# A change to a kernel

A Trainium2 kernel in Tile. Each change is traced through the code before it is run; then its result is given, and at the end why.

## The inputs

From the reference program:

~~~python
D_MODEL = 1024
BATCH = 1
SEQ = 512
DEPTH = 1
N_HEADS_A = 8
HEAD_DIM = 64
N_KV_GROUPS = 2
Q_PER_GROUP = N_HEADS_A // N_KV_GROUPS
D_ATTN = N_HEADS_A * HEAD_DIM
D_KV = N_KV_GROUPS * HEAD_DIM
CMP_BLOCK = 32
CMP_STRIDE = 16
CMP_HIDDEN = 256
SLC_BLOCK = 64
N_SELECT = 16
N_LOCAL = 2
WINDOW = 512
Q_CHUNK = 128
ATTN_SCALE = HEAD_DIM ** -0.5
NEG = -1e30
FORCE_SCORE = 1e4
D_RNN = D_MODEL
N_RNN_BLOCKS = 16
RNN_BLOCK = D_RNN // N_RNN_BLOCKS
CONV_WIDTH = 4
LRU_C = 8.0
D_FF = 4 * D_MODEL
EPS = 1e-6
IN_SIZES = (D_ATTN, D_KV, D_KV, D_KV, D_KV, D_KV, D_KV, N_HEADS_A * 3, D_RNN, D_RNN, D_MODEL, D_MODEL)
IN_SPLITS = tuple(int(v) for v in np.cumsum(IN_SIZES)[:-1])
D_IN = int(sum(IN_SIZES))
kernel_name = "hybrid_nsa_rglru_gated_block"
~~~

The reference program's inputs, by name, type and shape:

~~~text
x: float32 [1, 512, 1024]
norm1_w: float32 [1, 1024]
w_in: float32 [1, 1024, 5400]
cmp_pos_k: float32 [1, 32, 64]
cmp_pos_v: float32 [1, 32, 64]
cmp_k_w1: float32 [1, 2048, 256]
cmp_k_w2: float32 [1, 256, 64]
cmp_v_w1: float32 [1, 2048, 256]
cmp_v_w2: float32 [1, 256, 64]
conv_w: float32 [1, 4, 1024]
conv_b: float32 [1, 1024]
lru_w_a: float32 [1, 16, 64, 64]
lru_b_a: float32 [1, 1024]
lru_w_i: float32 [1, 16, 64, 64]
lru_b_i: float32 [1, 1024]
lru_lambda: float32 [1, 1024]
w_up_attn: float32 [1, 512, 1024]
w_up_rnn: float32 [1, 1024, 1024]
w_out: float32 [1, 1024, 1024]
norm2_w: float32 [1, 1024]
mlp_w1: float32 [1, 1024, 4096]
mlp_w2: float32 [1, 4096, 1024]
final_norm_w: float32 [1024]
~~~

## The kernel

This version passes the check below. Parts that the changes do not touch are left out, as marked.

~~~python
from contextlib import ExitStack
import concourse.bass as bass
import concourse.tile as tile
from concourse import mybir
from concourse._compat import with_exitstack
F32 = mybir.dt.float32
F32R = mybir.dt.float32r
BF16 = mybir.dt.bfloat16
NW = 10
AF = mybir.ActivationFunctionType
OP = mybir.AluOpType
AX = mybir.AxisListType
P = 128
S = 512
D = 1024
KD = D // P
NH = 8
NG = 2
DH = 64
NT = S // P
NCB = 32
EPS = 1e-6
ASC = DH ** -0.5
NEG = -1e30
FT = 32
CDF = 1
NTMP = 13
NWARM = 10
DMA_AHEAD = 5
CONV_AHEAD = 2
AV_LAG = 2
PORD = (1, 5, 6, 2, 7, 4, 3)
PLAST = (1, 5, 6, 2, 7, 4, 3)
SDVE = (15, 103)
PW = (1, 5, 6, 2, 7, 4, 3)
UORD = (0, 4, 1, 5, 2, 6, 3, 7)
WLO = "dd" * 14
HSEQ = "0PP1PP2PP3P"
TD = 2
QL = 6
YPOOL = (0,)
ML = 6
HLO = "dd"
ELO = "dd" * 7
LLO = "dd" * 14
PARTS = 2
MID = "kvgccccSTgcccc"
EAHEAD = (0, 0)
HPT = "mm"
HQD = 4
KPD = 3
XSTEP = 2
XN = 3
SCT = "av"
CDEL = 0
GSTEP = (2,) * 16
VEC = {}
_o = 0
for _n, _w in (("n1", 8), ("n2", 8), ("cw", 32), ("cb", 8), ("ba", 8), ("bi", 8), ("lam", 8)):
    VEC[_n] = (_o, _o + _w)
    _o += _w
NVEC = _o
RORDER = [(0, 0)] + [x for c in range(1, 8) for x in ((0, c), (1, c - 1))] + [(1, 7)]
@with_exitstack
def kernel_body(ctx: ExitStack, tc: tile.TileContext, a, out: bass.AP):
    nc = tc.nc
    pe, act, dve, pool, sp = nc.tensor, nc.scalar, nc.vector, nc.gpsimd, nc.sync
    const = ctx.enter_context(tc.tile_pool(name="const", bufs=1))
    ring = ctx.enter_context(tc.tile_pool(name="ring", bufs=1))
    wpool = ctx.enter_context(tc.tile_pool(name="wpool", bufs=3))
    tmp = ctx.enter_context(tc.tile_pool(name="tmp", bufs=NTMP))
    small = ctx.enter_context(tc.tile_pool(name="small", bufs=4))
    psum = ctx.enter_context(tc.tile_pool(name="psum", bufs=2, space=bass.MemoryType.PSUM))
    ctx.enter_context(tc.manual_schedule(engines={nc.tensor.engine, nc.sync.engine}))
    early = tc.manual_schedule(engines={pe.engine, sp.engine, act.engine, dve.engine, pool.engine})
    early.__enter__()
    def f(x):
        return x.bitcast(F32)
    RING = {"X": 16, "A": 8, "B": 8, "R": 16, "T": 8}
    def rt(tag, name, dt=F32):
        return ring.tile([P, S], dt, name=name, tag=tag, bufs=RING[tag])
    def tt(name, shape=None, dt=F32):
        return tmp.tile(shape or [P, S], dt, name=name, tag="tmp")
    def wt(name, dt=F32R):
        return wpool.tile([P, 1024], dt, name=name, tag="w", bufs=NW)
    def pt(tag, name, shape=None):
        return psum.tile(shape or [P, S], F32, name=name, tag=tag)
    def st(name, shape):
        return small.tile(shape, F32, name=name)
    warm = const.tile([P, S], BF16, name="warm")
    dve.memset(warm, 0.0)
    tiny = const.tile([P, 1], F32, name="tiny")
    dve.memset(tiny, 0.0)
    act.activation(tiny, tiny, AF.Exp)
    wps = pt("av", "warm_ps")
    for _ in range(NWARM):
        pe.matmul(wps, lhsT=warm[:, 0:P], rhs=warm, start=True, stop=True)
    vec = const.tile([P, NVEC], F32, name="vec")
    sp.dma_start(vec, a["vec"])
    def v(n, c, k=1):
        o = VEC[n][0] + c * k
        return vec[:, o:o + k]
    jobs = []
    hw = set()
    def job(src, n=1024, lo="dd", hi="aa", by="sw"):
        if by == "hw":
            hw.add(len(jobs))
        jobs.append((src, n, lo + hi))
    for t in range(4):
        job(None)
    job(a["wz"][0], by="hw")
    job(a["wz"][1], by="hw")
    VK = ((0, 3), (3, 6), (6, 8))
    for k0, k1 in VK:
        job(a["wv"][:, k0 * 280:k1 * 280], (k1 - k0) * 280, by="hw")
    job(a["wz"][2])
    job(a["wz"][3])
    for t in range(20, 36):
        job(a["wz"][t])
    tail = [a["wz"][4 + 2 * c + kind] for kind, c in RORDER] + [a["wua"][n] for n in range(4)]
    for w in tail:
        job(w)
    for j in UORD:
        job(a["wur"][j])
    WHEAD = len(jobs)
    for n, p in enumerate(PW):
        for u in range(2):
            jobs.append((("w", p, u), 1024, WLO[4 * n + 2 * u:][:2] + "aa"))
    CH = [[2 * n, 2 * n + 1] for n in range(6)] + [[12, 13, 14, 15]]
    NC = len(CH)
    CH = dict(enumerate(CH), w=[100, 101, 102, 103])
# ... lines 132 to 137 left out
    LHEAD = len(jobs) + len(units) - 14
# ... lines 139 to 145 left out
    raws, convs = {}, {}
    nxt = {"dma": 0, "conv": 0, "use": 0}
    def load(n):
        src, w, _ = jobs[n]
        if n in hw:
            raws[n] = const.tile([P, 1024], F32, name="vraw", tag="big", bufs=2) if n > 5 else wt("wraw", F32)
            sp.dma_start(raws[n][:, :w], src)
        else:
            raws[n] = wt("whi")
            pool.dma_start(raws[n][:, :w], src)
    def conv(n):
        src, w, _ = jobs[n]
        if n in hw:
            hi, lo = wt("whi"), wt("wlo")
            q = w // 2
            for m in range(2):
                sl = slice(m * q, (m + 1) * q)
                act.copy(hi[:, sl], raws[n][:, sl])
                pump(1, lambda sl=sl: dve.tensor_tensor(
                    lo[:, sl], raws[n][:, sl], f(hi[:, sl]), op=OP.subtract))
            pump(0)
        else:
            hi, lo = raws[n], wt("wlo")
            act.activation(lo[:, :w], f(hi[:, :w]), AF.Copy, scale=-1.0)
            pool.dma_start(lo[:, :w], src, accum_op=OP.add)
        convs[n] = (hi, lo)
        done.add(n)
    done = set()
    def dma_to(i):
        while nxt["dma"] <= min(i, len(jobs) - 1):
            n = nxt["dma"]
            src, w, _ = jobs[n]
            if n >= 4 and not isinstance(src, tuple):
                if n not in raws:
                    load(n)
                nxt["dma"] += 1
                continue
            if isinstance(src, tuple):
                if src[0] == NC - 1 and PLAST.index(src[1]) == 2 and nxt["use"] <= LHEAD:
                    break
                if src[0] == "w" and PW.index(src[1]) == 2 and nxt["use"] <= WHEAD:
                    break
                p_dma(*src)
                nxt["dma"] += 1
                continue
# ... lines 191 to 198 left out
            nxt["dma"] += 1
    def split(hi, lo, src, eng="d", he="a"):
        if he == "a":
            act.copy(hi, src)
        else:
            dve.tensor_copy(hi, src)
        (pool if eng == "p" else dve).tensor_tensor(lo, src, f(hi), op=OP.subtract)
    def conv_to(i, parts=1):
        while nxt["conv"] <= min(i, len(jobs) - 1):
            n = nxt["conv"]
            src, w, eng = jobs[n]
            dma_to(n)
            if not isinstance(src, tuple):
                if n not in done:
                    conv(n)
            else:
                hi = wt("whi")
                lo = wt("wlo")
                q = -(-w // (2 * parts)) * 2
                for m in range(parts):
                    sl = slice(m * q, min(w, (m + 1) * q))
                    if isinstance(jobs[n][0], tuple):
                        fn = lambda hi=hi, lo=lo, sl=sl, n=n, eng=eng, m=m: p_conv(jobs[n][0], m, hi[:, sl], lo[:, sl], eng[m])
                    else:
                        fn = lambda hi=hi, lo=lo, sl=sl, n=n, eng=eng, m=m: split(hi[:, sl], lo[:, sl], raws[n][:, sl], eng[m % 2], eng[2 + m % 2])
                    if m == 0:
                        fn()
                    else:
                        defer(m, fn)
                convs[n] = (hi, lo)
            nxt["conv"] += 1
    RPOS = {0: [(0, 0)], 1: [(0, 1)], 2: [(1, 1)], 3: [(1, 0)]}
    RW = {0: [(0, 0)], 1: [(0, 1)], 2: [(1, 1), (1, 0)]}
    if PW[1] == 2:
        RW = {0: [(0, 0)], 1: [(1, 0)], 2: [(0, 1), (1, 1)]}
    RLAST = {0: [(0, 0)], 1: [(0, 1)], 2: [(1, 1), (1, 0)]}
    BUSE = {1: (0, 0), 5: (0, 0), 6: (0, 0), 7: (0, 1), 2: (1, 0), 4: (0, 0), 3: (1, 1)}
    PREP = {5: ((0, 0), (0, 1), (0, 0)), 6: ((0, 0), (1, 1), (0, 0)), 7: ((0, 1), (1, 1), (0, 1)),
            4: ((0, 0), (1, 0), (0, 0))}
    AFTER = {1: (5,), 5: (6, 7), 6: (4,)}
    braw = {}
    def p_dma(n, prod, u):
# ... lines 241 to 243 left out
        if n == "w":
            if pos == 2 and u == 0:
                for x, y in RW[2][::-1] if RW[2][0] == (1, 1) else RW[2]:
                    for pr in CH[n]:
# ... lines 248 to 256 left out
        for x, y in (RLAST if last else RPOS).get(pos, ()):
            for pr in prs:
                r = rt("R" if last and x else "B", f"braw{pr}_{x}{y}")
                sp.dma_start(r, a["w2"][pr * 2 + x, y])
                braw[pr, x, y] = r
    def p_conv(key, m, hi, lo, eng):
        n, prod, u = key
        pr = CH[n][2 * u + m]
        split(hi, lo, braw[(pr,) + BUSE[prod]], eng)
        for nx in AFTER.get(prod, ()):
            o, i0, i1 = (braw[(pr,) + k] for k in PREP[nx])
            pool.tensor_tensor(o, i0, i1, op=OP.subtract)
    def wnext():
        i = nxt["use"]
        nxt["use"] += 1
        if ahead[0]:
            conv_to(i)
            dma_to(i + ahead[0])
            conv_to(i + ahead[1], PARTS)
        return convs.pop(i) if i in convs else raws[i]
    lanes = []
    late = []
    def pump(n, fn=None):
        if fn:
            late.append(fn)
        while len(late) > n:
            late.pop(0)()
# ... lines 284 to 287 left out
    def defer(n, fn):
        deferred.append((slot[0] + n, fn))
    def tick():
        slot[0] += 1
        due = [x for x in deferred if x[0] <= slot[0]]
        deferred[:] = [x for x in deferred if x[0] > slot[0]]
        for _, fn in due:
            fn()
        for ln in list(lanes):
            if next(ln, "end") == "end":
                lanes.remove(ln)
    def drain():
        while lanes or deferred:
            tick()
# ... lines 302 to 304 left out
    for i in range(NT):
        for c in range(2):
            xq[i, c] = tt(f"xq{i}{c}")
            sp.dma_start(xq[i, c], a["xt"][i, c])
    posr = const.tile([P, 2, 16], F32, name="posr")
    sp.dma_start(posr, a["pos"])
    craw = []
    def c_load():
        t = const.tile([P, 1024], F32, name=f"craw{len(craw)}", tag="big", bufs=2)
        sp.dma_start(t, a["cw1"][len(craw)])
        craw.append(t)
    ones = const.tile([P, P], F32, name="ones")
    dve.memset(ones, 1.0)
    ident = const.tile([P, P], F32, name="ident")
    pool.affine_select(ident, ones, pattern=[[-1, P]], compare_op=OP.is_equal, fill=0.0,
                       base=0, channel_multiplier=1)
    mhalf = const.tile([P, NT], F32, name="mhalf")
    dve.memset(mhalf, -0.5)
    def ss_pow(ps, nt, name, r):
        ms = st(name + "_ms", [P, nt])
        dve.tensor_tensor(ms, ps[:, :, 0], ps[:, :, 1], op=OP.add)
        dve.tensor_scalar(ms, ms, 1.0 / D, EPS, op0=OP.mult, op1=OP.add)
        pool.tensor_tensor(r, ms, mhalf[:, :nt], op=OP.pow)
        return r
    def ss_bcast(r, nt, name):
        pb = pt("av", name + "_b", [P, nt * P])
        for i in range(nt):
            pe.matmul(pb[:, i * P:(i + 1) * P], lhsT=r[:, i:i + 1].to_broadcast([P, P]), rhs=ident,
                      start=(i == 0), stop=True, skip_group_check=True)
        return pb
    o1 = tt("o1", [P, NT, NCB])
    pool.memset(o1, 1.0)
    m01 = const.tile([P, NT, NCB], F32, name="m01")
    pool.affine_select(m01, o1, pattern=[[P, NT], [-16, NCB]], compare_op=OP.is_ge, fill=0.0,
                       base=-31, channel_multiplier=1)
    mneg = const.tile([P, NT, NCB], F32, name="mneg")
    tri = const.tile([P, P], BF16, name="tri")
    pool.affine_select(tri, warm[:, 0:P], pattern=[[-1, P]], compare_op=OP.is_ge, fill=NEG,
                       base=0, channel_multiplier=1)
    identb = const.tile([P, P], BF16, name="identb")
    uc = const.tile([P, 8], F32, name="uc")
    ac = const.tile([P, 8], F32, name="ac")
    hb = const.tile([P, 16], F32, name="hb")
# ... lines 348 to 373 left out
    sel = const.tile([P, DH], F32, name="sel")
    pool.tensor_tensor(sel, ident[:, 0:DH], ident[:, DH:P], op=OP.add)
    consts = constants()
    ssq1 = const.tile([P, NT, 2], F32, name="ssq1")
    qps = [pt("mm", "q0"), pt("mm", "q1"), pt("s", "q2"), pt("s", "q3")]
    rb = const.tile([P, S], F32, name="rb")
    xwh, xwl, wq = [], [], []
    for k in range(KD):
        if k % 2 == 0:
# ... lines 383 to 385 left out
            nxt["use"] += 1
            nxt["conv"] += 1
        hs = slice((k % 2) * S, (k % 2 + 1) * S)
        xh = rt("R", f"xwh{k}", F32R)
        xl = rt("R", f"xwl{k}", F32R)
        act.copy(wh2[:, hs], raw[:, hs])
        act.activation(xh, xT[k], AF.Identity, scale=v("n1", k))
        dve.tensor_tensor(wl2[:, hs], raw[:, hs], f(wh2[:, hs]), op=OP.subtract)
        dve.scalar_tensor_tensor(xl, xT[k], v("n1", k), f(xh), op0=OP.mult, op1=OP.subtract)
        xwh.append(xh)
        xwl.append(xl)
        wq.append((wh2[:, hs], wl2[:, hs]))
        next(consts, None)
    for i in range(NT):
        for c in range(2):
            act.activation(xq[i, c], xq[i, c], AF.Square, accum_out=ssq1[:, i, c:c + 1])
    rc = const.tile([P, NT], F32, name="rc")
    rch = const.tile([P, NT], F32, name="rch")
    for k in range(KD):
        for t in range(3):
            for j in range(4):
                cs = slice(j * P, (j + 1) * P)
                l_, r_ = ((wq[k][0], xwh[k]), (wq[k][1], xwh[k]), (wq[k][0], xwl[k]))[t]
                pe.matmul(qps[j], lhsT=l_[:, cs], rhs=r_, start=(k == 0 and t == 0),
                          stop=(k == KD - 1 and t == 2))
        if k == 5:
            conv(4)
            rs_ = ss_pow(ssq1, NT, "n1", rc)
            dve.tensor_scalar(rch, rc, 0.5, None, op0=OP.mult)
        if k == 5:
            conv(5)
        if k == 6:
            rb_ps = ss_bcast(rs_, NT, "n1")
            act.copy(rb, rb_ps)
            conv(6)
            conv(7)
            load(9)
            load(8)
            c_load()
        if k == 1:
            load(4)
            load(5)
            load(6)
            load(7)
    nxt["use"], nxt["conv"] = 4, max(4, nxt["conv"])
    xnh, xnl = [], []
    for k in range(KD):
        xnh.append(rt("X", f"xnh{k}", F32R))
        xnl.append(rt("X", f"xnl{k}", F32R))
    def xn_part(k0, k1):
        for k in range(k0, k1):
            x32 = tt("x32")
            dve.scalar_tensor_tensor(x32, xT[k], v("n1", k), rb, op0=OP.mult, op1=OP.mult)
            act.copy(xnh[k], x32)
            pump(1, lambda k=k, x32=x32: dve.tensor_tensor(xnl[k], x32, f(xnh[k]), op=OP.subtract))
    qs = [rt("A", f"qs{h}", F32R) for h in range(NH)]
    def q_evac(j):
        q32 = tt("q32")
        dve.tensor_tensor(q32, qps[j], rb, op=OP.mult)
        e, o = qs[2 * j], qs[2 * j + 1]
        act.copy(e[0:64], q32[0:64])
        act.copy(o[64:128], q32[64:128])
        def lo():
            dve.tensor_tensor(e[64:128], q32[0:64], f(e[0:64]), op=OP.subtract)
            dve.tensor_tensor(o[0:64], q32[64:128], f(o[64:128]), op=OP.subtract)
        pump(1, lo)
    def unit_mm(ps, w, ah, al, ks, first=True, last=True, sl=slice(0, S), o=0, ticks=True):
        wh, wl = w
        n = len(ks)
        for i, k in enumerate(ks):
            c = slice(o + i * P, o + (i + 1) * P)
            pe.matmul(ps, lhsT=wh[:, c], rhs=ah[k][:, sl], start=(first and i == 0), stop=False)
            pe.matmul(ps, lhsT=wl[:, c], rhs=ah[k][:, sl], start=False, stop=False)
            pe.matmul(ps, lhsT=wh[:, c], rhs=al[k][:, sl], start=False, stop=(last and i == n - 1))
            if ticks and i % step[0] == step[0] - 1 and i < n - 1:
                tick()
    def full_unit(ah, al, name, evac, tag="mm"):
        w = wnext()
        ps = pt(tag, name)
        unit_mm(ps, w, ah, al, range(KD))
        evac(ps)
        tick()
    def z_unit(name, evac, tag="mm"):
        full_unit(xnh, xnl, name, evac, tag)
    def xw_unit(name, evac, tag):
        full_unit(xwh, xwl, name, evac, tag)
    kh, kl = {}, {}
    def k_evac(ps, br):
        k32 = tt("k32")
        dve.tensor_tensor(k32, ps, rb, op=OP.mult)
        for g in range(NG):
            rs, ro = slice(g * 64, g * 64 + 64), slice(64 - g * 64, 128 - g * 64)
            h = rt("B", f"kh{br}{g}", F32R)
            l = rt("B", f"kl{br}{g}", F32R)
            act.copy(h[rs], k32[rs])
            kh[br, g], kl[br, g] = h, l
        def lo():
            for g in range(NG):
                rs, ro = slice(g * 64, g * 64 + 64), slice(64 - g * 64, 128 - g * 64)
                h, l = kh[br, g], kl[br, g]
                dve.tensor_tensor(l[rs], k32[rs], f(h[rs]), op=OP.subtract)
                act.copy(h[ro], k32[rs])
                act.copy(l[ro], f(l[rs]))
        pump(1, lo)
    for j in range(4):
        q_evac(j)
    conv(9)
    load(10)
    xn_part(0, 3)
    conv(10)
    xw_unit("k0", lambda ps: k_evac(ps, 0), "t")
    conv(8)
    c_load()
    load(11)
    xn_part(3, 8)
    conv(11)
    pump(0)
    xw_unit("k1", lambda ps: k_evac(ps, 1), "t")
    vs = [const.tile([P, 2, NG, P], F32R, name=f"vs{i}", tag="vs", bufs=NT) for i in range(NT)]
    gt = const.tile([P, NT, 24], F32, name="gt")
    vps = [pt("mm", "v0"), pt("mm", "v1"), pt("s", "v2"), pt("s", "v3")]
    for k0, k1 in VK:
        wh, wl = wnext()
        for k in range(k0, k1):
            ws = slice((k - k0) * 280, (k - k0 + 1) * 280)
            for i in range(NT):
                isl = slice(i * P, (i + 1) * P)
                o_ = vps[i][:, :280]
                pe.matmul(o_, lhsT=xwh[k][:, isl], rhs=wh[:, ws], start=(k == 0), stop=False)
                pe.matmul(o_, lhsT=xwh[k][:, isl], rhs=wl[:, ws], start=False, stop=False)
                pe.matmul(o_, lhsT=xwl[k][:, isl], rhs=wh[:, ws], start=False, stop=(k == KD - 1))
        tick()
    for i in (2, 3, 0, 1):
        pv = vps[i][:, 0:256].rearrange("p (b g d) -> p b g d", b=2, g=NG)
        act.activation(vs[i][:, :, :, 0:64], pv, AF.Copy, scale=rc[:, i:i + 1])
        act.activation(gt[:, i, :], vps[i][:, 256:280], AF.Tanh, scale=rch[:, i:i + 1])
        for b in range(2):
            dve.scalar_tensor_tensor(vs[i][:, b, :, 64:128], pv[:, b], rc[:, i:i + 1], f(vs[i][:, b, :, 0:64]),
                                     op0=OP.mult, op1=OP.subtract)
        dve.tensor_scalar(gt[:, i, :], gt[:, i, :], 0.5, 0.5, op0=OP.mult, op1=OP.add)
    cw2k = const.tile([P, 2, P], F32, name="cw2k")
    sp.dma_start(cw2k, a["cw2k"])
    cw2v = const.tile([P, 2, DH], F32, name="cw2v")
    sp.dma_start(cw2v, a["cw2v"])
    kcd = const.tile([P, NG, 2, NCB], F32R, name="kcd")
    vcs = const.tile([2 * NCB, NG, P], F32R, name="vcs")
    ready = {}
    def gelu_t(x, t):
        act.activation(t, x, AF.Square)
        dve.tensor_scalar(t, t, 0.044715, 1.0, op0=OP.mult, op1=OP.add)
        dve.tensor_tensor(t, t, x, op=OP.mult)
        act.activation(t, t, AF.Tanh, scale=0.7978845608028654)
    def big(name, shape, dt=F32):
        return const.tile(shape, dt, name=name, tag="big", bufs=2)
    tc_ = {}
    tg_ = {}
    def t_evac(ps, w):
        for c in range(4):
            t = ring.tile([P, 4, 2, DH], F32R, name=f"tc{c}", tag="T", bufs=8)
            tv = t.rearrange("p j l (g n) -> p l g j n", g=NG)
            for g in range(NG):
                act.copy(tv[:, 0, g, :, NCB - 1], posr[:, w, c * 4:c * 4 + 4])
                dve.tensor_tensor(tv[:, 1, g, :, NCB - 1], posr[:, w, c * 4:c * 4 + 4],
                                  f(tv[:, 0, g, :, NCB - 1]), op=OP.subtract)
            tc_[w, c] = t
            tg_[w, c] = tv
        def part(c):
            m, s0 = c // 2, (c % 2) * 8
            for g in range(NG):
                pv = ps[g * 64:g * 64 + 64].rearrange("p (n s) -> p n s", s=16)
                for hf in range(2):
                    hs = slice(hf * 64, hf * 64 + 64)
                    src = pv[:, m:m + NCB - 1, s0 + hf:s0 + hf + 7:2]
                    h, l = (tg_[w, c][hs, x, g, :, 0:NCB - 1].rearrange("p j n -> p n j") for x in range(2))
                    act.copy(h, src)
                    pump(2, lambda l=l, h=h, src=src: dve.tensor_tensor(l, src, f(h), op=OP.subtract))
        for c in range(4):
            part(c)
    def cmp_finish(hp, w):
        hs = tt("hs", [P, 2 * P])
        act.copy(hs, hp)
        for _ in range(HQD):
            yield
        hq = pt("t", "hq", [P, 2, NG, NCB])
        for hf in range(2):
            pe.matmul(hq[:, hf].rearrange("p g n -> p (g n)"), lhsT=hs[:, hf * P:hf * P + P], rhs=sel,
                      start=(hf == 0), stop=True, skip_group_check=True)
        hx = tt("hx", [P, 2, NG, NCB])
        t1 = tt("ht1", [P, 2, NG, NCB])
        act.copy(t1, hq)
        for hf in range(2):
            dve.tensor_scalar(hx[:, hf], t1[:, hf], t1[:, hf, 0, NCB - 1:NCB], None, op0=OP.add)
        yield
        act.activation(t1, hx, AF.Square)
        dve.tensor_scalar(t1, t1, 0.044715, 1.0, op0=OP.mult, op1=OP.add)
        dve.tensor_tensor(t1, t1, hx, op=OP.mult)
        yield
        act.activation(t1, t1, AF.Tanh, scale=0.7978845608028654)
        dve.tensor_scalar(t1, t1, 0.5, 0.5, op0=OP.mult, op1=OP.add)
        dve.tensor_tensor(hx, hx, t1, op=OP.mult)
        for _ in range(KPD):
            yield
        if w == 0:
            kp = pt("t", "kp", [P, NG * NCB])
            for hf in range(2):
                pe.matmul(kp, lhsT=cw2k[:, hf, :], rhs=hx[:, hf].rearrange("p g n -> p (g n)"),
                          start=(hf == 0), stop=(hf == 1))
            kpv = kp.rearrange("p (g n) -> p g n", g=NG)
            act.copy(kcd[:, :, 0], kpv)
            dve.tensor_tensor(kcd[:, :, 1], kpv, f(kcd[:, :, 0]), op=OP.subtract)
        else:
            vp = pt("t", "vp", [NCB, NG, DH])
            for g in range(NG):
                for hf in range(2):
                    pe.matmul(vp[:, g, :], lhsT=hx[:, hf, g, :], rhs=cw2v[:, hf, :],
                              start=(g == 0 and hf == 0), stop=(hf == 1), skip_group_check=True)
            for m in range(2):
                rs = slice(m * NCB, (m + 1) * NCB)
                act.copy(vcs[rs, :, 0:64], vp)
                dve.tensor_tensor(vcs[rs, :, 64:128], vp, f(vcs[0:NCB, :, 0:64]), op=OP.subtract)
        yield
        ready["c", w] = True
    def cmp_units():
        for w in range(2):
            hp = pt(HPT, f"hid{w}", [P, 2 * P])
            for c in range(4):
                ws = cconv.pop(0)
                for jj in range(4):
                    for m in range(2):
                        pe.matmul(hp, lhsT=tc_[w, c][:, jj].rearrange("p l n -> p (l n)"),
                                  rhs=ws[m][:, jj * 256:jj * 256 + 256],
                                  start=(c == 0 and jj == 0 and m == 0), stop=(c == 3 and jj == 3 and m == 1))
                if c == 3:
                    lanes.append(cmp_finish(hp, w))
                yield
    ath = [rt("T", f"ath{k}", F32R) for k in range(4)]
    atl = [rt("T", f"atl{k}", F32R) for k in range(4)]
    def av_evac(av, g, i):
        up = tt("up", [64, S])
        act.copy(up, av[64:128])
        a32 = tt("a32", [P, 2, P])
        avv = av[0:64].rearrange("p (j e t) -> p j e t", j=2, e=2)
        upv = up.rearrange("p (j e t) -> p j e t", j=2, e=2)
        for e in range(2):
            dve.tensor_tensor(a32[e * 64:(e + 1) * 64], avv[:, :, e, :], upv[:, :, e, :], op=OP.add)
        def fin():
            for j in range(2):
                c = g * 2 + j
                cs = slice(i * P, (i + 1) * P)
                act.copy(ath[c][:, cs], a32[:, j, :])
                dve.tensor_tensor(atl[c][:, cs], a32[:, j, :], f(ath[c][:, cs]), op=OP.subtract)
        defer(1, fin)
    pcs = {}
    def cmp_probs(i):
        while ("c", 0) not in ready:
            yield
        for _ in range(CDEL):
            yield
        sc = pt(SCT, "sc", [P, NH, 2, NCB])
        for h in range(NH):
            g = h // 4
            pe.matmul(sc[:, h], lhsT=qs[h][:, i * P:(i + 1) * P], rhs=kcd[:, g],
                      start=(h == 0), stop=True, skip_group_check=True)
        pc = small.tile([P, NH, NCB], F32, name="pc", bufs=1)
        dve.scalar_tensor_tensor(pc, sc[:, :, 1], ASC, mneg[:, i, None, :].to_broadcast([P, NH, NCB]),
                                 op0=OP.mult, op1=OP.add)
        dve.scalar_tensor_tensor(pc, sc[:, :, 0], ASC, pc, op0=OP.mult, op1=OP.add)
        mx = st("cmx", [P, NH])
        dve.tensor_reduce(mx, pc, op=OP.max, axis=AX.X)
        dve.tensor_tensor(pc, pc, mx[:, :, None].to_broadcast([P, NH, NCB]), op=OP.subtract)
        yield
        act.activation(pc, pc, AF.Exp)
        yield
        dve.tensor_tensor(pc, pc, m01[:, i, None, :].to_broadcast([P, NH, NCB]), op=OP.mult)
        sm = st("csm", [P, NH])
        dve.tensor_reduce(sm, pc, op=OP.add, axis=AX.X)
        dve.tensor_scalar(sm, sm, 1e-20, None, op0=OP.max)
        dve.reciprocal(sm, sm)
        dve.tensor_tensor(sm, sm, gt[:, i, 0:24:3], op=OP.mult)
        dve.tensor_tensor(pc, pc, sm[:, :, None].to_broadcast([P, NH, NCB]), op=OP.mult)
        yield
        pcs[i] = pc
    items = [(i, g, br) for i in range(NT) for g in range(NG) for br in range(2)]
    probs = {}
    def s_lane():
        for n, (i, g, br) in enumerate(items):
# ... lines 672 to 679 left out
            per = S // nk if i < 2 else 1
            if i >= 2 and n % 2:
                store = [big("pr", [P, 2, 512]) for _ in range(2)]
                heads = [store[r // 2][:, r % 2, 0:nk] for r in range(4)]
            else:
                store = [tt("pr", [P, per, nk]) for _ in range(4 // per)]
                heads = [store[r // per][:, r % per, :] for r in range(4)]
            for h0 in range(0, 4, hpb):
# ... lines 688 to 695 left out
                pe.matmul(sb[:, :, i * P:nk], lhsT=identb, rhs=tri[:, None, :].to_broadcast([P, hpb, P]),
                          start=False, stop=True, skip_group_check=True)
                hsl = slice(h0, h0 + hpb)
                dve.tensor_reduce(mx[:, hsl], sb, op=OP.max, axis=AX.X)
                dve.tensor_scalar(nb[:, hsl], mx[:, hsl], -ASC, None, op0=OP.mult)
                def exps(h0=h0, sb=sb, heads=heads, nb=nb, sm=sm, hpb=hpb):
                    for r in range(hpb):
                        c = slice(h0 + r, h0 + r + 1)
                        act.activation(heads[h0 + r], sb[:, r, :], AF.Exp, bias=nb[:, c], scale=ASC,
                                       accum_out=sm[:, c])
# ... lines 706 to 708 left out
                    def fin(n=n, i=i, g=g, br=br, sm=sm, heads=heads):
                        rr = st("rr", [P, 4])
                        dve.tensor_scalar(rr, sm, 1e-20, None, op0=OP.max)
                        dve.reciprocal(rr, rr)
                        dve.tensor_tensor(rr, rr, gt[:, i, g * 12 + br + 1:g * 12 + br + 11:3], op=OP.mult)
                        for r in range(4):
                            dve.tensor_scalar(heads[r], heads[r], rr[:, r:r + 1], None, op0=OP.mult)
                        probs[n] = heads
                    defer(2, fin)
                yield
        ready["s", 0] = True
    def tr_step(src, rows, w_, av, first, last, fin=None):
        tp = pt("t", "tp", [rows, 4, P])
        for r in range(4):
            pe.transpose(tp[:, r, :], src(r), ident)
        tpv = tp.rearrange("p r t -> p (r t)")
        if rows == P:
            th = tt("th", [rows, S], F32R)
            tl = tt("tl", [rows, S], F32R)
            split(th, tl, tpv)
            parts = (th, tl)
        else:
            th = tt("th", [2 * rows, S], F32R)
            act.copy(th[0:rows], tpv)
            dve.tensor_tensor(th[rows:2 * rows], tpv, f(th[0:rows]), op=OP.subtract)
            parts = (th,)
        def mm():
            for m, t in enumerate(parts):
                pe.matmul(av, lhsT=w_, rhs=t, start=(first and m == 0), stop=(last and m == len(parts) - 1))
            if fin:
                fin()
        defer(AV_LAG, mm)
    def tr_lane():
        for n, (i, g, br) in enumerate(items):
            while n not in probs:
                yield
            for _ in range(1 if n else TD):
                yield
            if br == 0:
                av = pt("av", "av")
            if g == 0 and br == 0:
                lanes.append(cmp_probs(i))
            heads = probs.pop(n)
            for kb in range(i + 1):
                tr_step(lambda r: heads[r][:, kb * P:(kb + 1) * P], P, vs[kb][:, br, g, :], av,
                        br == 0 and kb == 0, False)
                if kb == i:
                    ready["tr", n] = True
                yield
            if br == 1:
                while i not in pcs or ("c", 1) not in ready:
                    yield
                tr_step(lambda r: pcs[i][:, g * 4 + r, :], NCB, vcs[:, g, :], av, False, True,
                        lambda av=av, g=g, i=i: av_evac(av, g, i))
                yield
    tga, tgb = [], []
    def gate_evac(n, ps):
        t = rt("R", f"tg{n}")
        act.activation(t, ps, AF.Tanh, scale=0.5)
        (tga if n < 8 else tgb).append(t)
    cconv = []
    def c_split():
        n = c_split.n
        if n == 8:
            return
        c_split.n += 1
        hi, lo = wt("chi"), wt("clo")
        for m in range(2):
            sl = slice(m * S, (m + 1) * S)
            act.copy(hi[:, sl], craw[n][:, sl])
            pump(1, lambda sl=sl: dve.tensor_tensor(lo[:, sl], craw[n][:, sl], f(hi[:, sl]), op=OP.subtract))
        cconv.append((hi, lo))
        if len(craw) < 8:
            c_load()
    c_split.n = 0
    cmp = cmp_units()
    ng = 0
    extra = {"k": lambda: (c_split(), c_split(), load(12)), "v": lambda: (conv(12), c_split()), "g": c_split}
    for x in MID + "g" * (16 - MID.count("g")):
        if ng < 1 and x in extra:
            extra[x]()
        if x == "c":
            next(cmp)
            c_split()
            if len(craw) > 5 and 13 not in raws:
                load(13)
            if len(craw) > 6 and 13 not in done:
                conv(13)
            tick()
        elif x == "T":
            pump(0)
            early.__exit__(None, None, None)
            ahead[:] = DMA_AHEAD, CONV_AHEAD
            lanes.append(tr_lane())
        elif x == "S":
            lanes.append(s_lane())
        elif x == "k":
            z_unit("kc", lambda ps: t_evac(ps, 0), "av")
        elif x == "v":
            z_unit("vc", lambda ps: t_evac(ps, 1), "av")
        else:
            step[0] = GSTEP[ng]
            z_unit(f"g{ng}", lambda ps, n=ng: gate_evac(n, ps))
            ng += 1
    while ("s", 0) not in ready:
        tick()
    ahead[:] = DMA_AHEAD, CONV_AHEAD
    step[0] = XSTEP
    xc, gg = {}, {}
    def xr_evac(c, ps):
        x = rt("A", f"xc{c}")
        act.activation(x, ps, AF.Identity, scale=v("cw", c * 4 + 3), bias=v("cb", c))
        for sft in (1, 2, 3):
            dve.scalar_tensor_tensor(x[:, sft:], ps[:, :S - sft], v("cw", c * 4 + 3 - sft), x[:, sft:],
                                     op0=OP.mult, op1=OP.add)
        xc[c] = x
    def gr_evac(c, ps):
        x = rt("B", f"gr{c}")
        act.copy(x, ps)
        t = tt("gt1")
        act.activation(t, x, AF.Square)
        dve.tensor_scalar(t, t, 0.044715, 1.0, op0=OP.mult, op1=OP.add)
        def g1():
            dve.tensor_tensor(t, t, x, op=OP.mult)
            act.activation(t, t, AF.Tanh, scale=0.7978845608028654)
        def g2():
            dve.scalar_tensor_tensor(x, t, 1.0, x, op0=OP.add, op1=OP.mult)
            gg[c] = x
        defer(1, g1)
        defer(2, g2)
    lru = {}
    def lru_lane():
        while ("tr", len(items) - 1) not in ready:
            yield
        for c in range(KD):
            if c % 4 == 0:
                h = big("lwh", [P, 1024], F32R)
                l = big("lwl", [P, 1024], F32R)
                for q in range(2):
                    qsl = slice(q * 512, q * 512 + 512)
                    raw = tt("lwraw", [P, 512])
                    sp.dma_start(raw, a["lw"][c // 4][:, qsl])
                    split(h[:, qsl], l[:, qsl], raw)
                    yield
            while c not in xc:
                yield
            xh = tt("xch", dt=F32R)
            xl = tt("xcl", dt=F32R)
            split(xh, xl, xc[c])
            for _ in range(4):
                yield
            tr = tt("lt")
            if c < 4:
                ti = tt("lti")
            else:
                ti = const.tile([P, S], F32, name=f"lti{c}", tag="vs", bufs=NT)
            for w, t in ((0, tr), (1, ti)):
                cs = slice(((c % 4) * 2 + w) * P, ((c % 4) * 2 + w + 1) * P)
                ps = pt("s", f"lg{w}")
                pe.matmul(ps, lhsT=h[:, cs], rhs=xh, start=True, stop=False)
# ... lines 869 to 871 left out
            def p1(c=c, tr=tr, ti=ti):
                dve.scalar_tensor_tensor(xc[c], ti, 1.0, xc[c], op0=OP.add, op1=OP.mult)
                act.activation(ti, tr, AF.Exp, scale=ac[:, c:c + 1], bias=ac[:, c:c + 1])
                act.activation(tr, tr, AF.Tanh, scale=uc[:, c:c + 1], bias=uc[:, c:c + 1])
            def p2(c=c, tr=tr, ti=ti):
                dve.tensor_scalar(tr, tr, 1e-30, None, op0=OP.max)
                dve.scalar_tensor_tensor(xc[c], ti, 1.0, xc[c], op0=OP.add, op1=OP.mult)
                lru[c] = (ti, tr)
# ... lines 880 to 882 left out
            if c % 4 == 3:
                while c not in lru or c not in gg:
                    yield
                lanes.append(scan_lane(range(c - 3, c + 1)))
    rn = {}
    rnh, rnl = [None] * 8, [None] * 8
    def rn_split(c):
        rnh[c] = rt("X", f"rnh{c}", F32R)
        rnl[c] = rt("X", f"rnl{c}", F32R)
        act.activation(rnh[c], rn[c], AF.Copy, scale=0.25)
        dve.scalar_tensor_tensor(rnl[c], rn[c], 0.25, f(rnh[c]), op0=OP.mult, op1=OP.subtract)
    def scan_lane(cs):
        for c in cs:
# ... lines 896 to 908 left out
    for n, (kind, c) in enumerate(RORDER):
        if n == XN:
            step[0] = 3
        if kind:
            z_unit(f"gr{c}", lambda ps: gr_evac(c, ps))
        else:
            z_unit(f"xr{c}", lambda ps: xr_evac(c, ps))
    def rn_lane():
        for c in range(4):
            rn_split(c)
            yield
# ... lines 920 to 930 left out
    def combos(p, x, h, tags=("X", "X", "A")):
        e, q = hp_, hf32
        if x == 0:
            t = const.tile([P, S], F32R, name=f"ha{p}", tag="vs", bufs=NT)
            split(t[:, 0:256], t[:, 256:512], h[:, 0:256])
            sb = tt("sb")
            pool.tensor_tensor(sb[:, 0:256], h[:, 0:256], h[:, 256:512], op=OP.subtract)
            q[p] = (h, sb)
            e[p, 1] = (t[:, 0:256], t[:, 256:512])
# ... lines 940 to 944 left out
        e[p, 4] = (hh[:, 256:512], hl[:, 256:512])
        sa = tt("sa")
        en = dve if p in SDVE else pool
        en.tensor_tensor(sa[:, 0:256], h0[:, 256:512], h[:, 256:512], op=OP.add)
        en.tensor_tensor(sa[:, 256:512], sa[:, 0:256], h0[:, 0:256], op=OP.subtract)
        en.tensor_tensor(sb[:, 256:512], h[:, 0:256], sa[:, 256:512], op=OP.subtract)
        def fin():
            for t, tag, pr in ((sa, tags[1], (5, 6)), (sb, tags[2], (7, 3))):
                sh, sl = rt(tag, f"sh{p}", F32R), rt(tag, f"sl{p}", F32R)
                split(sh, sl, t)
                for m in range(2):
                    ms = slice(m * 256, (m + 1) * 256)
                    e[p, pr[m]] = (sh[:, ms], sl[:, ms])
        if CDF:
# ... lines 959 to 961 left out
    def ur_evac(j, ps):
        dve.scalar_tensor_tensor(tgb[j], tgb[j], 1.0, ps, op0=OP.add, op1=OP.mult)
        dve.tensor_tensor(tga[j], tga[j], tgb[j], op=OP.add)
        combos(100 + j % 4, j // 4, tga[j], ("A", "B", "X"))
    for j in UORD:
        full_unit(rnh, rnl, f"ur{j}", lambda ps: ur_evac(j, ps))
    x2 = [[None] * 2 for _ in range(NT)]
    for i in range(NT):
# ... lines 970 to 977 left out
    ssq = const.tile([P, NT, 2], F32, name="ssq")
    r2 = const.tile([P, NT], F32, name="r2")
    hnh = [rt("R", f"hnh{j}", F32R) for j in range(KD)]
    hnl = [rt("R", f"hnl{j}", F32R) for j in range(KD)]
    def sumsq(i, c):
        junk = tt("junk")
        act.activation(junk, x2[i][c], AF.Square, accum_out=ssq[:, i, c:c + 1])
    def hn_lane(c, tags):
        for jj in range(4):
            j = c * 4 + jj
            tp = pt(tags[jj % len(tags)], f"xt{j}")
            for i in range(NT):
                pe.transpose(tp[:, i * P:(i + 1) * P], x2[i][c][:, jj * P:(jj + 1) * P], ident)
            act.activation(hnh[j], tp, AF.Identity, scale=v("n2", j))
            dve.scalar_tensor_tensor(hnl[j], tp, v("n2", j), f(hnh[j]), op0=OP.mult, op1=OP.subtract)
            yield
    def norm2():
        ms = st("n2_ms", [P, NT])
        dve.tensor_tensor(ms, ssq[:, :, 0], ssq[:, :, 1], op=OP.add)
        dve.tensor_scalar(ms, ms, 1.0 / D, EPS, op0=OP.mult, op1=OP.add)
        dve.reciprocal(r2, ms)
    bank = {}
    PTAG = {1: "s", 6: "s", 7: "s", 5: "t", 3: "t", 2: "av", 4: "av"}
    ADDS = {1: ((0, 0),), 6: ((0, 1),), 7: ((1, 0), (1, 1)), 5: ((1, 1),), 3: ((0, 1),), 2: ((0, 0),), 4: ((1, 0),)}
    LASTADD = {n: {y: p for p in o for y in ADDS[p]} for n, o in (("w", PW), (NC - 1, PLAST))}
    def p_mm(n, prod, u, q, w):
        wh, wl = w
        fresh = u == 0 and prod in (1, 5, 2, 4)
        end = 2 * u + 2 == len(CH[n])
        if fresh:
            bank[PTAG[prod], q] = pt(PTAG[prod], f"p{n}_{prod}{q}")
        ps = bank[PTAG[prod], q]
        for m in range(2):
            ah, al = hp_[CH[n][2 * u + m], prod]
            qs_ = slice(q * P, (q + 1) * P)
            ws = slice(m * S, (m + 1) * S)
            pe.matmul(ps, lhsT=ah[:, qs_], rhs=wh[:, ws], start=(fresh and m == 0), stop=False,
                      skip_group_check=True)
            pe.matmul(ps, lhsT=ah[:, qs_], rhs=wl[:, ws], start=False, stop=False, skip_group_check=True)
            pe.matmul(ps, lhsT=al[:, qs_], rhs=wh[:, ws], start=False, stop=(end and m == 1),
                      skip_group_check=True)
        if end:
            for t, c in ADDS[prod]:
                acc(n, 2 * t + q, c, ps, n in LASTADD and LASTADD[n][t, c] == prod)
        tick()
    def p_unit(n, prod, u):
        w = wnext()
        for q in range(2):
            p_mm(n, prod, u, q, w)
    def p_last(n, prod):
        ws = [wnext(), wnext()]
        for q in range(2):
            for u in range(2):
                p_mm(n, prod, u, q, ws[u])
    def h_evac(b, ps):
        h = tt("h32")
        act.activation(h, ps, AF.Relu)
        dve.tensor_tensor(h, h, h, op=OP.mult)
        combos(b // 2, b % 2, h)
    def h_unit(b):
        full_unit(hnh, hnl, f"h{b}", lambda ps: h_evac(b, ps))
    fins, pend = {}, []
    def flush():
        while pend:
            pend.pop(0)()
    def acc(n, i, c, ps, sq):
        dve.scalar_tensor_tensor(x2[i][c], ps, 0.5 if n == "w" else r2[:, i:i + 1], x2[i][c],
                                 op0=OP.mult, op1=OP.add)
        if n == NC - 1:
            flush()
        if not sq:
            return
        sumsq(i, c)
        if n == "w":
            return
        if i not in fins:
            m0 = st("n3_m0", [P, 1])
            dve.tensor_scalar(m0, ssq[:, i, c:c + 1], 1.0 / D, EPS, op0=OP.mult, op1=OP.add)
# ... lines 1056 to 1063 left out
        def fin():
            y0, y1 = rt("R", f"y{i}0"), rt("R", f"y{i}1")
            if i in YPOOL:
                pool.tensor_tensor(y0, xf, rs.to_broadcast([P, S]), op=OP.mult)
            else:
                act.activation(y0, xf, AF.Copy, scale=rs)
            dve.scalar_tensor_tensor(y1, x2[i][c], rs, fwb[c], op0=OP.mult, op1=OP.mult)
            for cc, y in ((c, y1), (c0, y0)) if i in YPOOL else ((c0, y0), (c, y1)):
                sp.dma_start(out[i, cc], y)
# ... lines 1073 to 1091 left out
    for x in units[2:]:
        if isinstance(x, str):
            h_unit(int(x[1:]))
        elif x[0] < NC - 1 or x[1] not in PLAST[QL:]:
            p_unit(*x)
        elif x[2] == 0:
# ... lines 1098 to 1102 left out
def kernel(**inputs):
# ... lines 1104 to 1109 left out
    def cols(x):
        return x.reshape(-1, P).T
    def tiles(w):
        k, m = w.shape
        return np.ascontiguousarray(
            w.reshape(k // P, P, m // P, P).transpose(2, 1, 0, 3).reshape(m // P, P, k))
# ... lines 1116 to 1134 left out
    arr["cw1"] = np.concatenate(cw1, axis=0)
    w2k = g["cmp_k_w2"][0].reshape(2, P, DH).transpose(1, 0, 2)
    arr["cw2k"] = np.concatenate([w2k, w2k], axis=2)
    arr["cw2v"] = g["cmp_v_w2"][0].reshape(2, P, DH).transpose(1, 0, 2)
    pos = [g[n][0].reshape(16, 2, DH).transpose(1, 2, 0).reshape(P, 1, 16) for n in ("cmp_pos_k", "cmp_pos_v")]
    arr["pos"] = np.concatenate(pos, axis=1)
    lw = np.zeros((KD, P, 2, P), np.float32)
    for w, n in enumerate(("lru_w_a", "lru_w_i")):
        b = g[n][0].reshape(KD, 2, DH, DH)
        for h in range(2):
            lw[:, h * DH:(h + 1) * DH, w, h * DH:(h + 1) * DH] = b[:, h]
    arr["lw"] = lw.reshape(2, 4, P, 256).transpose(0, 2, 1, 3).reshape(2, P, 1024)
    ua = tiles(g["w_up_attn"][0])
# ... lines 1148 to 1156 left out
    for n, x in arr.items():
        x = np.ascontiguousarray(x)
        arrays[f"in_{n}_dram"] = x
        aps[n] = nc.dram_tensor(f"in_{n}_dram", x.shape, _mybir.dt.from_np(x.dtype), kind="ExternalInput").ap()
    o = nc.dram_tensor("out_0_dram", (NT, 2, P, S), F32, kind="ExternalOutput").ap()
# ... lines 1162 to 1167 left out
~~~

## The check

Each version is built for the chip and then run in the instruction-level simulator with its race detector on. The run must end, and the outputs must be finite and agree with the reference within bounds. A version can fail by a data race, a semaphore race, a deadlock, NaN or inf, wrong values, a read of memory that it has not written, or a refusal by the build. The simulator fills memory that was never written with NaN and refuses most reads of bytes that still belong to an earlier tile. Tile gives a tile its slot at its first write; tiles of one tag take their slots in the order in which the code first writes them, while other ready work may be reordered; a deadlock over slots is found when the kernel is built.

## Change 1, to the kernel above

~~~diff
--- before.py
+++ after.py
@@ -53,7 +53,7 @@
 XN = 3
 SCT = "av"
 CDEL = 0
-GSTEP = (2,) * 16
+GSTEP = (2,) * 13 + (1,) * 3
 VEC = {}
 _o = 0
 for _n, _w in (("n1", 8), ("n2", 8), ("cw", 32), ("cb", 8), ("ba", 8), ("bi", 8), ("lam", 8)):
@@ -491,16 +491,17 @@
         q_evac(j)
     conv(9)
     load(10)
-    xn_part(0, 3)
-    conv(10)
+    xn_part(0, 4)
     xw_unit("k0", lambda ps: k_evac(ps, 0), "t")
+    xn_part(4, 6)
     conv(8)
     c_load()
     load(11)
-    xn_part(3, 8)
+    conv(10)
+    xn_part(6, 8)
+    xw_unit("k1", lambda ps: k_evac(ps, 1), "t")
+    pump(0)
     conv(11)
-    pump(0)
-    xw_unit("k1", lambda ps: k_evac(ps, 1), "t")
     vs = [const.tile([P, 2, NG, P], F32R, name=f"vs{i}", tag="vs", bufs=NT) for i in range(NT)]
     gt = const.tile([P, NT, 24], F32, name="gt")
     vps = [pt("mm", "v0"), pt("mm", "v1"), pt("s", "v2"), pt("s", "v3")]
@@ -538,29 +539,24 @@
     def big(name, shape, dt=F32):
         return const.tile(shape, dt, name=name, tag="big", bufs=2)
     tc_ = {}
-    tg_ = {}
     def t_evac(ps, w):
-        for c in range(4):
-            t = ring.tile([P, 4, 2, DH], F32R, name=f"tc{c}", tag="T", bufs=8)
-            tv = t.rearrange("p j l (g n) -> p l g j n", g=NG)
+        for m in range(2):
+            if m and not w:
+                conv(12)
+            T = tt("T", [P, 8, NG, NCB])
             for g in range(NG):
-                act.copy(tv[:, 0, g, :, NCB - 1], posr[:, w, c * 4:c * 4 + 4])
-                dve.tensor_tensor(tv[:, 1, g, :, NCB - 1], posr[:, w, c * 4:c * 4 + 4],
-                                  f(tv[:, 0, g, :, NCB - 1]), op=OP.subtract)
-            tc_[w, c] = t
-            tg_[w, c] = tv
-        def part(c):
-            m, s0 = c // 2, (c % 2) * 8
+                dve.tensor_copy(T[:, :, g, NCB - 1], posr[:, w, m * 8:m * 8 + 8])
             for g in range(NG):
                 pv = ps[g * 64:g * 64 + 64].rearrange("p (n s) -> p n s", s=16)
                 for hf in range(2):
-                    hs = slice(hf * 64, hf * 64 + 64)
-                    src = pv[:, m:m + NCB - 1, s0 + hf:s0 + hf + 7:2]
-                    h, l = (tg_[w, c][hs, x, g, :, 0:NCB - 1].rearrange("p j n -> p n j") for x in range(2))
-                    act.copy(h, src)
-                    pump(2, lambda l=l, h=h, src=src: dve.tensor_tensor(l, src, f(h), op=OP.subtract))
-        for c in range(4):
-            part(c)
+                    o_ = T[hf * 64:hf * 64 + 64, :, g, 0:NCB - 1].rearrange("p j n -> p n j")
+                    act.copy(o_, pv[:, m:m + NCB - 1, hf::2])
+            for c in (2 * m, 2 * m + 1):
+                t = ring.tile([P, 4, 2, DH], F32R, name=f"tc{c}", tag="T", bufs=8)
+                src = T[:, (c % 2) * 4:(c % 2) * 4 + 4].rearrange("p j g n -> p j (g n)")
+                act.copy(t[:, :, 0], src)
+                pump(1, lambda t=t, src=src: dve.tensor_tensor(t[:, :, 1], src, f(t[:, :, 0]), op=OP.subtract))
+                tc_[w, c] = t
     def cmp_finish(hp, w):
         hs = tt("hs", [P, 2 * P])
         act.copy(hs, hp)
@@ -783,11 +779,13 @@
     c_split.n = 0
     cmp = cmp_units()
     ng = 0
-    extra = {"k": lambda: (c_split(), c_split(), load(12)), "v": lambda: (conv(12), c_split()), "g": c_split}
+    extra = {"k": lambda: (load(12), c_split()), "v": c_split, "g": c_split}
     for x in MID + "g" * (16 - MID.count("g")):
         if ng < 1 and x in extra:
             extra[x]()
         if x == "c":
+            if not cconv:
+                c_split()
             next(cmp)
             c_split()
             if len(craw) > 5 and 13 not in raws:
~~~

### Trace

1. The diff in order.
- `GSTEP` becomes `(2,) * 13 + (1,) * 3`: more `tick()` calls inside g13 to g15.
- The projection section moves `conv(10)`, `conv(11)`, `conv(8)` and the `xn_part` splits around `k0` and `k1`. This touches tag "w" (10 slots), tag "big" (2) and tag "tmp" (13).
- `t_evac` now gathers into a tmp tile `T`, then splits into the "T" ring tiles. `conv(12)` moves inside it, and the pump depth goes from 2 to 1.
- `extra`: "k" has one `c_split` instead of two, and "v" loses `conv(12)`.
- The "c" branch gains `if not cconv: c_split()`.

2. "w" slots around k0 and k1. After the q matmuls the live tiles are the pairs of jobs 4, 5, 6, 7 and whi9, nine in all. `conv(9)` makes ten. `load(10)` on Pool must wait for job 4, which the k0 matmuls release. Does k0 need anything behind that wait? It needs `convs[4]`, `xwh`, `xwl` and a "t" bank, all issued earlier, so it runs. Then whi10 takes one slot and whi8 the other. wlo8, written by DVE in `conv(8)`, waits for k1 on PE. The k1 matmuls read job 5 and xwh/xwl only, so they proceed. wlo8 and whi11 take job 5's pair.

3. wlo10 is next, written by ACT in `conv(10)`. Ten are live (6, 7, 8, 9 as pairs, whi10, whi11), so ACT stops until the v matmuls of job 6 finish. Could those need ACT? Their weights hi6/lo6 were converted in the k loop, and `vps` banks come from `q_evac`, which is earlier on DVE. k1 stands before them on PE and also needs no ACT work. Job 6 then frees two slots, for wlo10 and wlo11. hi8/lo8 were issued ahead of `conv(10)`. There is no cycle.

4. "big" here: raws6, raws7, raws8, craw0, craw1. craw1 waits on SP for `conv(8)`, whose DVE half waits only for k1. Nothing PE needs for k1 sits behind it on SP.

5. `xn_part` now covers (0,4), (4,6), (6,8). All eight k are covered before kc. The last subtraction is flushed by `pump(0)` after k1.

6. `t_evac` values. Old: column c*4+j, source s = (c%2)*8 + hf + 2j, block shift m = c//2. New: T[:, j'] with j' = 0..7 and source `hf::2`, so s = 2j'+hf, and pos column m*8+j'. For c=3, j=3: old column 15, s = 14+hf, m=1; new j'=7 gives the same. Shapes: `o_` is [64,31,8] and the source is [64,31,8]. `t[:, :, 0]` is [P,4,64] and `src` is [P,4,64]. Column n=31 is written by the DVE copy before the ACT split reads it. PSUM is read by ACT alone, which is legal. The memory layout `p j l (g n)` is unchanged.

7. `conv(12)` at w=0, m=1: is raws[12] present? Extra "k" runs `load(12)` first, in slots freed by v. g1 takes job 12 much later. Closed.

8. Now the count of `c_split`. Eight calls are needed (n = 0..7), and each leaves its second subtraction in `late`, because of `pump(1, lambda sl=sl: dve.tensor_tensor(lo[:, sl], ...))`. Someone later must pump it. Old order: "k" two, "v" one, "g" one, then four "c" calls give eight before "S" and "T". "T" runs `pump(0)` and flushes the last half.

9. New order over MID = "kvgccccSTgcccc": "k" n=0, "v" n=1, "g" n=2, and four "c" give n=3,4,5,6. So seven exist at "T". The next "g" has ng = 1, so `if ng < 1 and x in extra` is false. The fifth "c" finds cconv = [c4, c5, c6], pops c4 in `next(cmp)`, then calls `c_split` with n=7.

10. In that call `late` is empty after "T". m=0 is appended, length 1, nothing runs. m=1 is appended, length 2, so m=0 runs. The closure writing `lo[:, 512:1024]` from craw7 remains. `cconv.append((hi, lo))` still adds the pair.

11. Who pumps afterwards? The sixth, seventh and eighth "c" call `c_split`, but `if n == 8: return` stands ahead of any pump. The added `if not cconv` never fires: the list holds c5, c6, c7 at the sixth, c6, c7 at the seventh and c7 at the eighth. `tick()` handles `deferred` and `lanes`, not `late`. `conv` pumps only for n in hw (jobs 4 to 8), all used. `conv_to`'s printed path for tuple jobs uses `defer`. `xn_part`, `q_evac`, `k_evac` and `t_evac` have already run. Lines inside s_lane and near `defer` are left out; no printed line there pumps.

12. The reader: the eighth `next(cmp)` is w=1, c=3, with ws = (chi7, clo7). For jj=2, m=1 it reads `ws[1][:, 512:768]`, and for jj=3 `ws[1][:, 768:1024]`. clo7 got its slot by the write of columns 0..511. Columns 512..1023 were never written by clo7, and the slot was formerly another "w" tile's. No later line of program order can repair this, since the matmul is already emitted.

13. Would a slot deadlock in the build come earlier? At c#4 the live tiles are 12, 13, c4, c5, c6. wnext for g1 then asks for whi14 to whi17 and wlo14, and c#5 adds chi7 and clo7: seven requests. g1, c4, c5, c6 release eight on PE before the eighth matmul group. That fits. `load(13)` at c#1 (len(craw)=6) and `conv(13)` at c#2 (7) also find slots, counting 9 and 10 live.

14. The earlier pops are safe: c#1 pops c0 while only c2's half is pending, c#4 pops c3 while c5's is pending. tc lo for w=1, c=3 is pending after `t_evac` and is flushed by the "g" `c_split`. The GSTEP change only adds ticks.

15. Weighing: the slot chains close and `t_evac` is equivalent, but delaying one `c_split` past the flush at "T" leaves the low half of c7 unwritten when the last compression matmuls read it. It is certain on every schedule, barring an unseen pump. The forecast is a refused read of bytes not written by this tile.

Verdict before the run: it reads memory that it has not written, or goes out of bounds (chance of passing: 5 in 100).

### Result

The version read memory that it had not written, or went out of bounds.

~~~text
RuntimeError: Attempt to read data for sbuf tensor clo_1064 (id: 218) accessed memory that's potentially conflicting with
  - chi_942 (line 85, id: 196)
~~~

## Trying a fix

Steps 9 to 12 found it: `clo_1064` is the clo7 of the eighth `c_split`, whose second half stays in `late`; `chi_942` (id 196, "w" slot) is the earlier tile there. That half must be emitted before the eighth `next(cmp)`; flushing inside that `c_split` needs no later caller.

~~~diff
--- before.py
+++ after.py
@@ -775,4 +775,6 @@
             pump(1, lambda sl=sl: dve.tensor_tensor(lo[:, sl], craw[n][:, sl], f(hi[:, sl]), op=OP.subtract))
         cconv.append((hi, lo))
+        if n == 7:
+            pump(0)
         if len(craw) < 8:
             c_load()
~~~

The eighth `c_split` now runs at the fifth "c" and writes both halves of its low tile, three groups before their reader. `late` holds nothing else there. No tile is added, so "w" demand is unchanged; craw7 gains one DVE read before its "big" slot is freed, ahead of the first `big("pr")` at n = 9. A later fault hidden by the stop, perhaps from the extra `GSTEP` ticks, is the remaining risk. Chance of passing: 88 in 100.

The patched version passed the check.

The run confirms the cause: the added lines act only at n = 7, and with them the refused read is gone. The patch cures the fault, though it was not run on a chip. It gives up no part of the change and no overlap that the printed lines show, since no later printed line would have run that closure. A `pump(0)` ahead of the return at `if n == 8:` would be another place.

## Why change 1 failed

The rule comes from the code: `pump(1, …)` keeps the newest closure in `late`, and it is not traced until someone pumps again, although `cconv.append((hi, lo))` already offers the pair. Before the change all eight calls came ahead of "T", whose `pump(0)` flushed the last half.

A chip would be harmed too (not run): the matmuls would take stale `chi` values as the low-order half of the weights.

The trace in hindsight. Steps 9 to 12 decided it. Recounted, the `cconv` contents at the fifth to eighth "c", the columns 512 to 1023, step 13's seven requests against eight releases, and step 14's pending halves all hold. Step 5 is wrong on one harmless detail: the last `xn_part` subtraction is run by the `pump(1, lo)` of `k_evac` inside k1, and the `pump(0)` after k1 flushes that `lo` instead. Step 11 rested partly on left-out lines, in `s_lane` and near `defer`; the message and the repair at n = 7 settle that nothing there flushed the closure in time. The patched version passes, which also settles for the checker the doubts over slot chains in steps 2 to 4 and 13 and over the new `t_evac` in step 6. The trace named no second fault, and none showed.

To carry over. When a change moves calls that queue work through a lagging `pump(1, …)`, find for each call, and above all for the one that is now last, the pump that next runs its held closure, and see that this pump comes in the code before the first reader of what the closure writes.
